# A change to a kernel

A Trainium2 kernel in raw Bass. Each change is traced through the code before it is run; then its result is given, and at the end why.

## The inputs

From the reference program:

~~~python
D_MODEL = 1024
BATCH = 1
SEQ = 1024
DEPTH = 1
DEC_BATCH = 8
DEC_SEQ = 1
PAST_LEN = 8192
PAGE_SIZE = 128
D_MIX = D_MODEL
D_HGRN = D_MIX // 2
D_S5 = D_MIX - D_HGRN
HGRN_HEAD_DIM = 128
HGRN_HEADS = D_HGRN // HGRN_HEAD_DIM
HGRN_CHUNK = 64
S5_GROUP_CH = 16
S5_GROUPS = D_S5 // S5_GROUP_CH
S5_STATE = 64
D_FF = ((8 * D_MODEL // 3 + 127) // 128) * 128
CONV_W = 3
D_IN_PROJ = 4 * D_HGRN + D_S5
ALPHA = (2 * DEPTH) ** 0.25
BETA = (8 * DEPTH) ** -0.25
LN_EPS = 1e-5
RMS_EPS = 1e-6
F_FLOOR = 1e-20
kernel_name = "hymba_hgrn2_s5_convffn_deepnorm_step"
~~~

The reference program's inputs, by name, type and shape:

~~~text
x_prompt: float32 [1, 1024, 1024]
x_sample: float32 [8, 1, 1024]
state_hgrn: float32 [1, 8, 4, 128, 128]
state_s5_re: float32 [1, 8, 32, 64]
state_s5_im: float32 [1, 8, 32, 64]
cache_ffn_conv: float32 [1, 8, 2, 5632]
w_in: float32 [1, 1024, 2560]
hgrn_lb_logits: float32 [1, 512]
hgrn_norm_g: float32 [1, 128]
s5_lambda_re: float32 [1, 32, 64]
s5_lambda_im: float32 [1, 32, 64]
s5_log_dt: float32 [1, 32]
s5_b_re: float32 [1, 32, 64, 16]
s5_b_im: float32 [1, 32, 64, 16]
s5_c_re: float32 [1, 32, 16, 64]
s5_c_im: float32 [1, 32, 16, 64]
s5_d: float32 [1, 512]
w_glu: float32 [1, 512, 512]
w_out: float32 [1, 1024, 1024]
ln1_g: float32 [1, 1024]
ln1_b: float32 [1, 1024]
w_ffn_up: float32 [1, 1024, 5632]
ffn_conv_w: float32 [1, 3, 5632]
ffn_conv_b: float32 [1, 5632]
w_ffn_down: float32 [1, 2816, 1024]
ln2_g: float32 [1, 1024]
ln2_b: float32 [1, 1024]
~~~

## The kernel

This version passes the check below. Parts that the changes do not touch are left out, as marked.

~~~python
import concourse.bass as bass
from concourse import mybir
from contextlib import ExitStack
F32 = mybir.dt.float32
F32R = mybir.dt.float32r
ALU = mybir.AluOpType
ACT = mybir.ActivationFunctionType
P = 128
D = 1024
KD = D // P
TP = 1024
NS = 8
T = TP + NS
NB = 3
CW = T // NB
# ... lines 16 to 20 left out
G = 32
# ... lines 22 to 32 left out
PARTS = [(0, 4), (4, 4), (8, 4), (12, 4), (16, 6)]
NK = max(n for _, n in PARTS[:-1])
# ... lines 35 to 40 left out
PI_SAFE = 3.1415925
# ... lines 42 to 44 left out
LAST = [(m, b) for m in range(2) for b in range(NB)] + [(m, b) for b in range(NB) for m in range(2, KD)]
HELD = 2 * NB
ACT_LEVEL = 6
HB = CH // 2
# ... lines 49 to 54 stand in the diff
def unit_of(kind, h):
    return F_N + 3 * h + kind
DIRECT = (14, 15)
def rows_of(n):
# ... lines 59 to 87 left out
        last = len(rows_of(n)) - 1
# ... lines 89 to 112 left out
        elif step in ("a+", "b+"):
# ... lines 114 to 118 left out
        elif step in ("kt", "kv", "o"):
            o.append((step, h - 1))
        elif step in ("f0", "f1", "f2"):
# ... lines 122 to 157 left out
        elif step in ("zh", "zl"):
# ... lines 159 to 239 left out
        elif s[0] in parts:
# ... lines 241 to 261 left out
    for q, (j0, nk) in enumerate(PARTS[1:]):
# ... lines 263 to 303 left out
    before, user = {}, {}
# ... lines 305 to 313 left out
class Lane:
    def __init__(self, eng, own):
        self.eng, self.own, self.count, self.last = eng, own, {}, None
    def __call__(self, ins, event=None, by=1):
        if isinstance(event, tuple):
            ins.then_inc(event[0], by)
            self.last = event
            return event
        sem = self.own if event is None else event
# ... lines 323 to 325 left out
        self.last = (sem, self.count[key])
        return self.last
    def sync(self, token=None):
        token = token or self.last
        if token:
            self.eng.wait_ge(*token)
def layer(nc, xT, w_units, w_v, w_glu, w_out, w_up, w_dn, s5q, s5p, dskip, lbl, normg, lnp, convp, s0, cache_old,
          yT, hp, s5st, cache_new, hs, cache_row0):
    ctx = ExitStack()
    with ctx:
        def sb(name, shape, dt=F32, c=ctx):
            return c.enter_context(nc.sbuf_tensor(name, shape, dt))
        def sem(name):
            return ctx.enter_context(nc.semaphore(name))
# ... lines 340 to 348 left out
        ones_ln = sb("ones_ln", [P, P])
        eps_rms, eps_ln = sb("eps_rms", [P, 1]), sb("eps_ln", [P, 1])
        lb, oml, lbt = sb("lb", [P, HEADS]), sb("oml", [P, HEADS]), sb("lbt", [P, 3, HEADS])
        ng, ln_sb = sb("ng", [P, 1]), sb("ln_sb", [P, 4, KD])
        psum = ctx.enter_context(nc.psum_tensor("psum", [P, 8, 512], F32))
# ... lines 354 to 363 left out
        lam = sb("lam", [P, 3, G // 2], F32, pa)
# ... lines 365 to 378 left out
        sm = sb("sm", [P, 28, G // 2], F32, pa)
# ... lines 380 to 411 left out
        R = sb("R", [P, KD, T])
# ... lines 413 to 419 left out
        AH, AL = sb("AH", [P, NK, T], F32R), sb("AL", [P, NK, T], F32R)
        TH = sb("TH", [P, 4, KH, QW], F32R)
        RS = sb("RS", [P, T])
        sqacc = RS[:, 0:2 * CW].rearrange("p (i n) -> p i n", i=2)
# ... lines 424 to 429 left out
        hb = [sb(f"hb{i}", [P, T]) for i in range(2)]
# ... lines 431 to 438 left out
        def sems(names):
            return (sem(x) for x in names.split())
        def two(name):
            return [sem(f"{name}{i}") for i in range(2)]
        loaded = two("loaded")
        hi_done, lo_done = sems("hi_done lo_done")
        mm_done = sem("mm_done")
# ... lines 446 to 452 stand in the diff
        x_hi, x_lo = sems("x_hi x_lo")
# ... lines 454 to 460 stand in the diff
        sf_ready, sq_ready, rms_e, o_full, o_out = sems("sf_ready sq_ready rms_e o_full o_out")
        vs_out, vb_in, sn_ready = sems("vs_out vb_in sn_ready")
        dg_used = sem("dg_used")
        ab_rows_in = [sem(f"ab_rows_in{i}") for i in range(HEADS)]
        g_hi, g_lo = sems("g_hi g_lo")
        z_ready, z_hi, z_lo, m_hi, m_lo = sems("z_ready z_hi z_lo m_hi m_lo")
        stage_in = [sem(f"stage_in{m}") for m in range(KD - 2)]
        wo_hi, wo_lo, out_done, out_evac = sems("wo_hi wo_lo out_done out_evac")
        acc1, mean1, xc1, sq1, sq1_low, sq_high = sems("acc1 mean1 xc1 sq1 sq1_low sq_high")
        sq1_all, sq2_all = sems("sq1_all sq2_all")
        var1, rstd1, t1, x1_hi, x1_lo, y_out = sems("var1 rstd1 t1 x1_hi x1_lo y_out")
        last_done, last_evac = sems("last_done last_evac")
# ... lines 473 to 478 stand in the diff
        w_hi, c_lo, w_lo, w_sum = sems("w_hi c_lo w_lo w_sum")
        tile_done, group_done, down_done, piece, mix = sems("tile_done group_done down_done piece mix")
        h_full = two("h_full")
        rs_out = [sem(f"rs_out{i}") for i in range(4)]
        down_evac = sem("down_evac")
        r_saved = two("r_saved")
        t_sum, t_hi, t_lo = sems("t_sum t_hi t_lo")
        block = ctx.enter_context(nc.Block())
        def banks(slot):
            return psum[:, 3 * slot:3 * slot + 3, 0:CW]
# ... lines 489 to 511 left out
        def blk(b):
            return slice(CW * b, CW * b + CW)
        def evacuated_last(m, b):
            return last_evac, LAST.index((m, b)) + 1
        def square(n):
# ... lines 517 to 522 stand in the diff
            i = int(x[2]) - 1
            return raw[int(x[1]) - 1][:, HW * i:HW * i + HW]
        def in_raw(n):
            return loaded[n % 2], 16 * (n // 2 + 1)
# ... lines 527 to 533 left out
        def staged(m):
            return (RS[:, :], ub[0][:, 2:2 + T], ub[1][:, 2:2 + T], hb[1][:, :])[STAGE[m]]
# ... lines 536 to 579 left out
        def _(sp):
# ... lines 581 to 584 left out
            def load_x(k):
                if k >= X_BUFS:
                    sp.wait_ge(x_lo, k - X_BUFS + 1)
                sp.dma_start(xb[k % X_BUFS], xT[k]).then_inc(row_in[k], 16)
# ... lines 589 to 592 left out
            def load_u(c):
                sp.wait_ge(st_out[c % 3], 16 * (c // 3 + 1))
                if c == 0:
                    sp.wait_ge(consts, 1)
# ... lines 597 to 609 left out
            sp.dma_start(lam[:, :, :].rearrange("p f n -> p (f n)"), s5q).then_inc(lam_in, 16)
            for k in range(3, X_BUFS):
                load_x(k)
            for src, dst in ((lbl, lbt[:, 0, :]), (normg, ng[:, :]), (lnp, ln_sb[:, :, :])):
                sp.dma_start(dst, src).then_inc(small_in, 16)
            sp.wait_ge(dconsts, 2)
            for r in range(PR):
                sp.dma_start(dk[32 * r:32 * r + 16, :, :], dskip.rearrange("j (c r q) -> r j c q", r=PR, q=2)[r]).then_inc(small_in, 16)
# ... lines 618 to 623 left out
            for k in range(KD):
                if k == X_BUFS:
                    sp.wait_ge(x_lo, KD)
                sp.dma_start(V[:, k, :], w_v[k]).then_inc(row_in[k], 16)
            sp.dma_start(XS[:, :, :], xT[:, :, TP:T].rearrange("k p n -> p k n")).then_inc(xs_in, 16)
            sp.dma_start(cache_row0, cache_old[:, 1, :]).then_inc(y_out, 16)
            for step in ORDER:
# ... lines 631 to 642 left out
                elif kind == "s5_d" and step[2] == 0:
                    sp.wait_ge(k_ready, 2 * (c + 1))
# ... lines 645 to 713 left out
                elif kind == "res_load":
# ... lines 715 to 717 left out
                    for m in range(KD):
                        sp.dma_start(R[:, m, :], xT[m]).then_inc(row_in[m], 16)
# ... lines 720 to 730 left out
            def weights_in(w):
# ... lines 732 to 736 left out
                else:
                    j0, nk = PARTS[j]
# ... lines 739 to 772 left out
            for b0, b1 in ((0, 2), (2, NB)):
                sp.wait_ge(x1_hi, KD * b1)
                for m in range(KD):
                    sp.dma_start(rscr[m][:, CW * b0:CW * b1], R[:, m, CW * b0:CW * b1]).then_inc(r_saved[b0 // 2], 16)
            for (kind, j), before, nxt in zip(STAGES[1:], STAGES, STAGES[2:] + [None]):
# ... lines 778 to 810 left out
                else:
# ... lines 812 to 815 left out
                    sp.wait_ge(group_done, group_count(JT - 1, GROUPS[-1][0]))
                    for m in range(KD):
                        if m >= 4:
                            weights_in(("last", j, m))
# ... lines 820 to 830 stand in the diff
            sp.wait_ge(hp_saved, 16 * HEADS)
            sp.wait_ge(hs_saved, 16 * HEADS)
            for s in range(2):
                sp.wait_ge(cache_out[s], 16 * JT)
        @block.scalar
        def _(act):
# ... lines 837 to 840 left out
            def split_hi(n, count, slot, width):
# ... lines 842 to 844 left out
                me(act.activation(wh[slot][:, 0:width], raw[slot][:, 0:width], ACT.Copy), hi_done)
            def out_hi(m):
                act.wait_ge(stage_in[m - 2], 16)
                act.wait_ge(*freed(("kv", HEADS - 1, 1)))
                me(act.activation(WOH[m - 2][:, :], WOR[m - 2][:, :], ACT.Copy), wo_hi)
            for k in range(KD):
                act.wait_ge(row_in[k], 16)
                me(act.activation(XH[:, k, :], xb[k % X_BUFS], ACT.Copy), x_hi)
                if k == 0:
                    act.wait_ge(w0_in, 16)
                    me(act.activation(wh[0][:, half_w[0]], raw[0][:, half_w[0]], ACT.Copy), w0_hi)
                if k == 1:
                    act.wait_ge(loaded[0], 16)
# ... lines 858 to 865 stand in the diff
                return psum[:, 6 + b, :], (free[b], k + 1)
            for step in ORDER:
                kind, c = step[0], step[1]
                if kind == "unit":
# ... lines 870 to 873 left out
                    if c < GLU_N:
# ... lines 875 to 886 left out
                        if c < F_N:
                            for b in range(NB):
                                nn = min(CW, TP - b * CW) // L
                                me(act.activation(dst[:, 0:TP].rearrange("p (t n) -> p n t", t=L)[:, 43 * b:43 * b + nn, :],
                                                  psum[:, 3 * s + b, 0:nn * L].rearrange("p (n t) -> p n t", t=L), ACT.Copy))
                            me(act.activation(dst[:, TP:T], psum[:, 3 * s + 2, CW - NS:CW], ACT.Copy), evacuated(c))
# ... lines 893 to 895 left out
                        else:
                            me(act.activation(b3(dst), banks(s), ACT.Copy), evacuated(c))
# ... lines 898 to 966 left out
                elif kind == "o":
# ... lines 968 to 973 left out
                    me(act.activation(O[:, TP:T], ps[:, 0:NS], ACT.Copy), fr)
                    me.sync()
                    for b in range(NB):
                        me(act.activation(KTQ[:, blk(b)], O[:, blk(b)], ACT.Square), sq_ready)
                    exp_and_ln()
                    held["exp_and_ln"] = True
                elif kind == "ms":
# ... lines 981 to 985 left out
                    me(act.activation(KTQ[:, blk(b)], ps[:, 0:CW], ACT.Ln, bias=eps_rms[:, :]), fr)
                    me.sync()
                    me(act.activation(KTQ[:, blk(b)], KTQ[:, blk(b)], ACT.Exp, scale=-0.5), rms_e)
                elif kind == "gelu":
# ... lines 990 to 992 left out
                    me(act.activation(XH[:, c, 0:TP].rearrange("p (n t) -> p n t", t=L), ys[c][:, NS:NS + NL, :], ACT.Copy))
                    me(act.activation(XH[:, c, TP:T], ys[c][:, 0:NS, 0], ACT.Copy), g_hi)
                elif kind == "mix":
                    act.wait_ge(mm_done, OUT_N)
                    if c < HEADS - 1:
                        act.wait_ge(ab_rows_in[c], 16 * (GC + 1))
                        me(act.activation(XH[:, c, :], zb[c], ACT.Copy), m_hi)
                    else:
                        b = step[2]
                        act.wait_ge(o_full, NB * c + b + 1)
                        me(act.activation(XH[:, c, blk(b)], O[:, blk(b)], ACT.Copy), m_hi)
                elif kind == "wv":
                    for k in range(KD):
                        act.wait_ge(row_in[k], 32)
# ... lines 1007 to 1018 stand in the diff
            def hi(w):
                kind, j, x = w
                for u in BEFORE[w]:
                    if u == ("tile", 0, 0) or u == ("tile", 0, 1):
# ... lines 1023 to 1039 left out
                act.activation(dst, src, ACT.Copy).then_inc(w_hi, 1)
            def layer_norm1():
# ... lines 1042 to 1044 left out
                for b in range(NB):
                    for m in range(KD):
                        act.wait_ge(xc1, KD * b + m + 1)
                        n = KD * b + m - SQ_SLOTS
                        if n >= 0:
                            act.wait_ge(*square_used(n))
                        me(act.activation(square(KD * b + m), R[:, m, blk(b)], ACT.Square), sq1)
# ... lines 1052 to 1068 left out
            def evacuate_tile(j, s):
# ... lines 1070 to 1079 left out
                act.activation(b3(ub[s][:, 2:2 + T]), banks(s), ACT.Copy).then_inc(u_full, 1)
                act.activation(b3(hb[s][:, :]), banks(s), ACT.Identity, scale=cp[s][:, 2:3], bias=cp[s][:, 3:4]).then_inc(h_full[s], 1)
            def take(j, name, group, s, b, bank):
                act.wait_ge(group_done, group_count(j, group))
                act.wait_ge(conv_done, 2 * (j - 1) + s + 1)
                act.activation(ubq(s, b), psum[:, bank, 0:QW], ACT.Copy).then_inc(piece, 1)
            def tap(j, s):
# ... lines 1087 to 1094 left out
                act.activation(hb[s][:, :], ub[s][:, 2:2 + T], ACT.Identity, scale=cp[s][:, 2:3], bias=cp[s][:, 3:4]).then_inc(h_full[s], 1)
            def silu(j):
                act.wait_ge(conv_done, 2 * j + 2)
                act.activation(hb[1][:, :], hb[1][:, :], ACT.Silu).then_inc(silu_done, 1)
            def gated_hi(j):
# ... lines 1100 to 1103 left out
                act.activation(gated("H", j - PARTS[q][0]), a_row(j), ACT.Copy).then_inc(a_hi, 1)
            def high(x):
                act.wait_ge(t_sum, T_SUMS.index(x) + 1)
                if x[:2] in ("T1", "T4"):
                    act.wait_ge(tile_done, 2 * (PLAIN - 1))
                act.activation(t_high(x), t_sums(x), ACT.Copy).then_inc(t_hi, 1)
            for s in range(2):
                evacuate_tile(0, s)
            for (kind, j), before, nxt in zip(STAGES[1:], STAGES, STAGES[2:] + [None]):
# ... lines 1113 to 1195 left out
                else:
                    act.wait_ge(group_done, group_count(JT - 1, GROUPS[-1][0]))
                    gated_hi(held_row)
                    for m in range(2, KD):
# ... lines 1200 to 1203 left out
                        n = PARTS[j][1] * P
                        act.activation(XH[:, m, 0:n], raw[m % 2][:, 0:n], ACT.Copy).then_inc(w_hi, 1)
            exp_and_ln()
            for s in range(2):
# ... lines 1208 to 1241 stand in the diff
            def split_lo(n, slot, width):
                pool.wait_ge(hi_done, n + 1)
                me(pool.tensor_tensor(wl[slot][:, 0:width], raw[slot][:, 0:width], wh[slot][:, 0:width].bitcast(F32), ALU.subtract), lo_done)
            me(pool.memset(ident[:, :], 0.0))
            me.sync()
            me(pool.affine_select(out=ident[:, :], in_=ident[:, :], compare_op=ALU.not_equal, fill=1.0, base=0,
# ... lines 1248 to 1254 left out
            me(pool.affine_select(out=wide_masks[:, 0, :], in_=wide_masks[:, 0, :], compare_op=ALU.not_equal, fill=1.0, base=0,
                                  pattern=[[-1, P]], channel_multiplier=1))
            for l, hh in enumerate(LEVELS[:ACT_LEVEL - 1]):
# ... lines 1258 to 1260 left out
                me(pool.affine_select(out=v, in_=v, compare_op=ALU.is_ge, fill=0.0, base=0,
                                      pattern=[[-2 * hh, P // (2 * hh)], [0, hh]], channel_multiplier=1))
                me.sync()
                me(pool.affine_select(out=v, in_=v, compare_op=ALU.is_ge, fill=0.0, base=hh - 1,
                                      pattern=[[2 * hh, P // (2 * hh)], [0, hh]], channel_multiplier=-1),
                   consts if l == ACT_LEVEL - 2 else None)
# ... lines 1267 to 1279 left out
            def add_squares_x1(b, m):
# ... lines 1281 to 1284 left out
                pool.tensor_tensor(a, square(KD * b) if m == 1 else a, square(KD * b + m), ALU.add).then_inc(sq1_low, 1)
            for b in range(NB):
                acc = hb[1][:, blk(b)]
                top = KD - 1 if b < NB - 1 else KD - 2
                for m in range(1, top + 1):
# ... lines 1290 to 1295 left out
                    summed = me(pool.tensor_tensor(acc, R[:, 0, blk(b)] if m == 1 else acc, R[:, m, blk(b)], ALU.add),
                                acc1 if m == top else None)
                    if b and m == 2:
# ... lines 1299 to 1301 left out
                        pool.wait_ge(sq_high, 2 * b)
                        pool.tensor_tensor(sqacc[:, 0, :], sqacc[:, 0, :], sqacc[:, 1, :], ALU.add).then_inc(sq1_all, 1)
            for k in range(1, 5):
                add_squares_x1(NB - 1, k)
            def lo(w):
# ... lines 1307 to 1314 left out
                pool.tensor_tensor(dst, src, high.bitcast(F32), ALU.subtract).then_inc(w_lo, 1)
# ... lines 1316 to 1322 left out
            def add_squares(b, m):
                pool.wait_ge(sq2, KD * b + m + 1)
                a = sqacc[:, 0, :]
                if m == 1 and b:
                    pool.wait_ge(var2, b)
                pool.tensor_tensor(a, square(KD * b) if m == 1 else a, square(KD * b + m), ALU.add).then_inc(sq_used, 1)
# ... lines 1329 to 1335 stand in the diff
                        me.sync(summed)
                    summed = me(pool.tensor_tensor(acc, R[:, 0, blk(b)] if m == 1 else acc, R[:, m, blk(b)], ALU.add),
                                racc2 if m == top else None)
                    if b and m == 3 - b:
                        for k in range(1, 5):
# ... lines 1341 to 1346 stand in the diff
                w_h, w_l = wh[slot][:, k * P:(k + 1) * P], wl[slot][:, k * P:(k + 1) * P]
                for p_, (w, x) in enumerate(((w_h, xh), (w_h, xl), (w_l, xh))):
                    ins = nc.tensor.matmul(psum[:, 3 * slot + b, 0:CW], w, x[:, k, blk(b)],
                                           start=(first and p_ == 0), stop=(last and p_ == 2))
                return ins
            def products(slot, k, xh, xl, first, last, needs=((), (), ())):
                w_h, w_l = wh[slot][:, k * P:(k + 1) * P], wl[slot][:, k * P:(k + 1) * P]
                for p_, (w, x) in enumerate(((w_h, xh), (w_h, xl), (w_l, xh))):
                    for event in needs[p_]:
                        pe.wait_ge(*event)
                    for b in range(NB):
                        ins = nc.tensor.matmul(psum[:, 3 * slot + b, 0:CW], w, x[:, k, CW * b:CW * b + CW],
                                               start=(first and p_ == 0), stop=(last and p_ == 2))
                return ins
            class Use:
                def __init__(self, name):
# ... lines 1363 to 1365 left out
                    self.ps = psum[:, 6 + self.b, :]
                def done(self, ins):
                    ins.then_inc(fill[self.b], 1)
            def out_rows(i, rows):
                m, b = OUTS[i]
                for k in rows:
                    w_h, w_l = (w[m - 2][:, k * P:(k + 1) * P] for w in (WOH, WOL))
                    for p_, (w, x) in enumerate(((w_h, XH), (w_h, XL), (w_l, XH))):
                        last = nc.tensor.matmul(psum[:, out_bank(i), 0:CW], w, x[:, k, blk(b)],
# ... lines 1375 to 1379 left out
            pe.wait_ge(dconsts, 1)
            for i in range(WARM):
                nc.tensor.matmul(psum[:, 5, 0:P], ones_rms[:, :], ones_ln[:, :], start=True, stop=True)
            for step in ORDER:
# ... lines 1384 to 1414 left out
                elif kind == "values":
# ... lines 1416 to 1419 left out
                    for k in range(KD):
                        if c == NC:
                            pe.wait_ge(row_in[k], 32)
# ... lines 1423 to 1431 left out
                elif kind == "s5_k":
                    pe.wait_ge(ca_ready, c + 1)
# ... lines 1434 to 1443 left out
                elif kind == "s5_w":
                    pe.wait_ge(wb_ready, c + 1)
# ... lines 1446 to 1572 left out
            def mean_x1(b):
# ... lines 1574 to 1576 left out
                if b < NB - 1:
                    nc.tensor.matmul(psum[:, 6, 0:CW], ones_ln[:, :], hb[1][:, blk(b)], start=True, stop=True).then_inc(mean1, 1)
# ... lines 1579 to 1581 left out
                nc.tensor.matmul(psum[:, 6, 0:CW], ones_ln[:, :], R[:, KD - 1, blk(b)], start=False, stop=True).then_inc(mean1, 1)
            def variance_x1(b):
                if b < NB - 1:
# ... lines 1585 to 1587 left out
                    nc.tensor.matmul(psum[:, 7, 0:CW], ones_ln[:, :], sqacc[:, 0, :], start=True, stop=True).then_inc(var1, 1)
# ... lines 1589 to 1592 left out
                pe.wait_ge(sq_high, 2 * (b + 1))
                nc.tensor.matmul(psum[:, 7, 0:CW], ones_ln[:, :], sqacc[:, 1, :], start=False, stop=True).then_inc(var1, 1)
# ... lines 1595 to 1654 left out
            def up_pair(j, before):
                e = j - PLAIN
                for name, combo in GROUPS:
# ... lines 1658 to 1688 left out
                    if e == 0 and product_of in ("P4", "P5", "P6", "P7"):
                        x = {"P4": "T4", "P5": "T1", "P6": "T2", "P7": "T3"}[product_of] + name[2]
                        pe.wait_ge(t_lo, T_PARTS.index(x) + 1)
# ... lines 1692 to 1698 left out
            def down(q, before):
                j0, nk = PARTS[q]
                for m in range(KD):
                    pe.wait_ge(*low_done(("down", q, m)))
                    if m == 0:
                        pe.wait_ge(a_lo, j0 + nk)
# ... lines 1705 to 1709 left out
                    for k in range(nk):
                        for b in range(NB):
                            last = three(3 * (m % 2) + b, (wh[m % 4], wl[m % 4]), k, AH[:, k, blk(b)], AL[:, k, blk(b)], k == 0, k == nk - 1)
# ... lines 1713 to 1720 left out
            q, (j0, nk) = len(PARTS) - 1, PARTS[-1]
            def group(i, ks):
                m, b = LAST[i]
                bank = LAST_BANKS[i % HELD]
                for k in ks:
                    r = slice(k * P, (k + 1) * P)
                    w_h, w_l = (wh[m][:, r], wl[m][:, r]) if m < 2 else (XH[:, m, r], XL[:, m, r])
                    for p_, (w, x) in enumerate(((w_h, "H"), (w_h, "L"), (w_l, "H"))):
                        last = nc.tensor.matmul(psum[:, bank, 0:CW], w, gated(x, k)[:, blk(b)],
                                                start=(k == 0 and p_ == 0), stop=(k == nk - 1 and p_ == 2))
                if k == nk - 1:
                    last.then_inc(last_done, 1)
            def mean(b):
# ... lines 1734 to 1740 stand in the diff
                pe.wait_ge(*evacuated_last(KD - 1, b))
                nc.tensor.matmul(psum[:, 6, 0:CW], ones_ln[:, :], R[:, KD - 1, blk(b)], start=False, stop=True).then_inc(mean2, 1)
            def variance(b):
                pe.wait_ge(sq2_all, b + 1)
                if b:
                    pe.wait_ge(rstd2, b)
                nc.tensor.matmul(psum[:, 7, 0:CW], ones_ln[:, :], sqacc[:, 0, :], start=True, stop=True).then_inc(var2, 1)
            for i in range(HELD):
# ... lines 1749 to 1756 left out
                group(i, range(NK))
            for k in range(NK, nk):
                pe.wait_ge(a_lo, j0 + k + 1)
                for i in range(HELD):
                    group(i, [k])
            for i in range(HELD, len(LAST)):
                m, b = LAST[i]
# ... lines 1764 to 1785 stand in the diff
            me = Lane(dve, dve_own)
            TT, TS, STT = dve.tensor_tensor, dve.tensor_scalar, dve.scalar_tensor_tensor
            def use(name):
                b, k = USES[name]
                dve.wait_ge(fill[b], k + 1)
                return psum[:, 6 + b, :], (free[b], k + 1)
            me(dve.memset(ones_rms[:, :], 1.0 / P))
            me(dve.memset(ones_ln[:, :], 1.0 / D), dconsts)
            me(dve.memset(eps_rms[:, :], RMS_EPS))
            me(dve.memset(dk[:, :, :], 0.0))
            me(dve.memset(psum[:, 6:8, 0:P], 0.0))
            me(dve.memset(eps_ln[:, :], LN_EPS), dconsts)
            def do(ins, event=None):
                me(ins, event)
                me.sync()
            def S(i):
                return sm[:, i, :]
            def powers(A, top):
                m, n = 1, A.shape[2]
                while m < top:
                    w = min(m, top - m)
                    src = A[:, :, :, 1:1 + w]
                    f = [A[:, i, :, m:m + 1].unsqueeze(1).to_broadcast([P, 2, n, w]) for i in range(2)]
                    u_ = [x[:, 0:2 * n * w].rearrange("p (i r n) -> p i r n", i=2, r=n) for x in (ta5, tb5)]
                    me(TT(u_[0], src, f[0], ALU.mult))
                    do(TT(u_[1], src, f[1], ALU.mult))
                    me(TT(A[:, 0, :, m + 1:m + 1 + w], u_[0][:, 0], u_[1][:, 1], ALU.subtract))
# ... lines 1813 to 1823 stand in the diff
                do(STT(S(9), S(10), -TWO_PI_2, S(9), ALU.mult, ALU.add))
                do(STT(S(9), S(10), -TWO_PI_3, S(9), ALU.mult, ALU.add))
                me(TS(S(4), S(9), PI_SAFE, -PI_SAFE, ALU.min, ALU.max))
# ... lines 1827 to 1835 stand in the diff
                me(dve.memset(PW[:, 0, :, 0], 1.0))
                me(dve.memset(PW[:, 1, :, 0], 0.0))
                me(dve.memset(E[:, 0, :, 0], 1.0))
                me(dve.memset(E[:, 1, :, 0], 0.0))
                me(TT(S(14), S(8), S(8), ALU.mult))
                do(TT(S(15), lim, lim, ALU.mult))
                ar, ai = PW[:, 0, :, 1], PW[:, 1, :, 1]
                me(TS(S(13), ar, -1.0, None, ALU.add))
                do(TT(S(14), S(14), S(15), ALU.add))
                me(dve.reciprocal(S(14), S(14)))
                me(TT(S(15), S(13), S(8), ALU.mult))
                me(TT(S(16), ai, lim, ALU.mult))
                me(TT(S(17), ai, S(8), ALU.mult))
                do(TT(S(18), S(13), lim, ALU.mult))
                me(TT(S(15), S(15), S(16), ALU.add))
                do(TT(S(17), S(17), S(18), ALU.subtract))
                me(TT(S(5), S(17), S(14), ALU.mult))
                do(TT(S(4), S(15), S(14), ALU.mult))
                x, y = cos, sin
                for i in range(3):
                    ox, oy = S(19 + 2 * i), S(20 + 2 * i)
                    me(TT(S(25), x, x, ALU.mult))
                    me(TT(S(26), y, y, ALU.mult))
                    do(TT(S(27), x, y, ALU.mult))
                    me(TT(ox, S(25), S(26), ALU.subtract))
                    do(TS(oy, S(27), 2.0, None, ALU.mult))
                    x, y = ox, oy
                powers(PW[:, :, :, :], L)
            def split(dst, src, hi):
                return TT(dst, src, hi.bitcast(F32), ALU.subtract)
            for k in range(KD):
# ... lines 1867 to 1869 left out
                    dve.wait_ge(w0_hi, 1)
                    me(split(wl[0][:, half_w[0]], raw[0][:, half_w[0]], wh[0][:, half_w[0]]), w0_lo)
                if 1 <= k <= 2:
                    dve.wait_ge(hi_done, k)
# ... lines 1874 to 1881 stand in the diff
            me.sync()
            me(TT(lb[:, :], lbt[:, 2, :], lbt[:, 2, :], ALU.subtract))
            me.sync()
            me(TS(oml[:, :], lb[:, :], -1.0, 1.0, ALU.mult, ALU.add))
            def s5_prep(c):
# ... lines 1887 to 1892 left out
                for i, (x, y) in enumerate(((bre, bim), (bim, bre))):
                    me(TT(t0[i], x, bc(S(4)), ALU.mult))
                    me(TT(t1[i], y, bc(S(5)), ALU.mult))
# ... lines 1896 to 1898 left out
                me(TT(bb[0][:, :, :], t0[0], t1[0], ALU.subtract))
                do(TT(bb[1][:, :, :], t0[1], t1[1], ALU.add))
# ... lines 1901 to 1904 left out
                do(TT(u1, bj(cim), bt(PWv[:, 1]), ALU.mult))
                do(TT(CA[0][:, :, :, :], u0, u1, ALU.subtract))
                me(TT(u0, bj(cre), bt(PWv[:, 1]), ALU.mult))
                do(TT(u1, bj(cim), bt(PWv[:, 0]), ALU.mult))
                do(STT(CA[1][:, :, :, :].rearrange("p r t j -> p (r t j)"), ta5[:, 0:PR * (L + 1) * 16], -1.0,
                       tb5[:, 0:PR * (L + 1) * 16], ALU.mult, ALU.subtract), ca_ready)
# ... lines 1911 to 1913 left out
                if c == 0:
                    dve.wait_ge(consts, 1)
# ... lines 1916 to 2079 left out
            for step in ORDER:
# ... lines 2081 to 2100 left out
                elif kind == "level":
                    if first_level:
                        dve.wait_ge(consts, 2)
# ... lines 2104 to 2135 left out
                elif kind == "unit" and c >= OUT_N:
                    m = c - OUT_N
                    dve.wait_ge(mm_done, c + 1)
                    dve.wait_ge(row_in[m], 48)
                    me(STT(b3(R[:, m, :]), b3(R[:, m, :]), ALPHA, banks(c % 2), ALU.mult, ALU.add), evacuated(c))
            def evacuate(i):
                m, b = OUTS[i]
                dve.wait_ge(out_done, i + 1)
                dve.wait_ge(row_in[m], 48)
# ... lines 2145 to 2150 left out
            def add_squares(b):
                a = sqacc[:, 1, :]
                for m in (6, 7):
                    dve.wait_ge(sq1, KD * b + m + 1)
                    if m > 6:
                        dve.wait_ge(sq_high, 2 * b + 1)
# ... lines 2157 to 2193 left out
            def low(x):
                dve.wait_ge(t_hi, T_PARTS.index(x) + 1)
                dve.tensor_tensor(t_low(x), t_sums(x), t_high(x).bitcast(F32), ALU.subtract).then_inc(t_lo, 1)
# ... lines 2197 to 2228 left out
            def low_up(j, x):
# ... lines 2230 to 2232 left out
                TT(half(wl, i), src, half(wh, i).bitcast(F32), ALU.subtract).then_inc(c_lo, 1)
            def gated_lo(j):
                dve.wait_ge(a_hi, j + 1)
                k = j - PARTS[part_of(j)][0]
                TT(gated("L", k), a_row(j), gated("H", k).bitcast(F32), ALU.subtract).then_inc(a_lo, 1)
            def conv(j, s):
# ... lines 2239 to 2243 left out
                STT(h_[:, TP:T], w[:, 12:20], w[:, 1:2], h_[:, TP:T], ALU.mult, ALU.add).then_inc(h0_ready, 1)
                dve.wait_ge(h0_ready, 2 * j + s + 1)
                STT(h_[:, 0:TP], u_[:, 0:TP], w[:, 0:1], h_[:, 0:TP], ALU.mult, ALU.add)
                STT(h_[:, TP:T], w[:, 4:12], w[:, 0:1], h_[:, TP:T], ALU.mult, ALU.add).then_inc(conv_done, 1)
            def gate(j):
# ... lines 2249 to 2251 left out
                TT(a_row(j), hb[0][:, :], hb[1][:, :], ALU.mult).then_inc(a_ready, 1)
            def c11(j, p):
                dve.wait_ge(group_done, group_count(j, f"P2{p}"))
                dve.wait_ge(piece, piece_count(j, f"P1{p}"))
                TT(ubq(0, 2 * p), ubq(0, 2 * p), psum[:, p, 0:QW], ALU.add).then_inc(mix, 1)
            def c22(j, p):
                dve.wait_ge(group_done, group_count(j, f"P7{p}"))
                dve.wait_ge(piece, piece_count(j, f"U4{p}"))
                TT(ubq(1, 2 * p + 1), ubq(1, 2 * p + 1), psum[:, 3 + p, 0:QW], ALU.add).then_inc(mix, 1)
            def c21(j, p):
                dve.wait_ge(group_done, group_count(j, f"P4{p}"))
                dve.wait_ge(piece, piece_count(j, f"U2{p}"))
                TT(ubq(1, 2 * p), ubq(1, 2 * p), psum[:, 3 + p, 0:QW], ALU.add).then_inc(mix, 1)
            combine_rows(0, 0)
            conv(0, 0)
            for (kind, j), before, nxt in zip(STAGES[1:], STAGES, STAGES[2:] + [None]):
# ... lines 2268 to 2331 left out
                elif kind == "down":
                    conv(before[1], 1)
                    for m in range(KD):
# ... lines 2335 to 2337 left out
                        if j == 0:
                            STT(r, r, ALPHA, banks(m % 2), ALU.mult, ALU.add).then_inc(down_evac, 1)
# ... lines 2340 to 2359 left out
            def center(b):
                dve.wait_ge(mean2, b + 1)
                for m in range(KD):
                    dve.wait_ge(*evacuated_last(m, b))
                    me(TT(R[:, m, blk(b)], R[:, m, blk(b)], psum[:, 6, 0:CW], ALU.subtract), xc2)
            def add_last_squares(b):
                a = sqacc[:, 1, :]
                if b:
                    dve.wait_ge(var2, b)
                for m in (6, 7):
                    dve.wait_ge(sq2, KD * b + m + 1)
                    if m > 6:
                        dve.wait_ge(sq_high, 2 * (NB + b) + 1)
                    TT(a, square(KD * b + 5) if m == 6 else a, square(KD * b + m), ALU.add).then_inc(sq_high, 1)
            def scale(b, ms=range(KD)):
                dve.wait_ge(rstd2, b + 1)
# ... lines 2376 to 2382 stand in the diff
                if (m, b) == (3, 1):
                    center(0)
                elif (m, b) == (5, 1):
                    add_last_squares(0)
                elif (m, b) == (6, 1):
                    scale(0, range(3))
                elif (m, b) == (7, 1):
                    scale(0, range(3, KD))
# ... lines 2391 to 2404 stand in the diff
def _layout(x_prompt, x_sample, state_hgrn, state_s5_re, state_s5_im, cache_ffn_conv, w_in, hgrn_lb_logits, hgrn_norm_g,
            s5_lambda_re, s5_lambda_im, s5_log_dt, s5_b_re, s5_b_im, s5_c_re, s5_c_im, s5_d, w_glu, w_out, ln1_g, ln1_b,
            w_ffn_up, ffn_conv_w, ffn_conv_b, w_ffn_down, ln2_g, ln2_b):
    import numpy as np
# ... lines 2409 to 2454 left out
~~~

## The check

Each version is built for the chip and then run in the instruction-level simulator with its race detector on. The run must end, and the outputs must be finite and agree with the reference within bounds. A version can fail by a data race, a semaphore race, a deadlock, NaN or inf, wrong values, a read of memory that it has not written, or a refusal by the build. The simulator fills memory that was never written with NaN and refuses most reads of bytes that still belong to an earlier tile.

## Change 1, to the kernel above

~~~diff
--- before.py
+++ after.py
@@ -49,6 +49,13 @@
 SB = CH // 4
 LAST_BANKS = [3 * m + b for m, b in LAST[:HELD]]
 SQ_SLOTS = 6
+END = NB - 1
+SHIFT_OF = 6
+END_SQUARES = (6, 0, 1, 2, 3, 4, 5, 7)
+END_POOL = (0, 1)
+END_ACT = (2, 0, 3, 1, 4)
+END_DVE = (5, 6, 7)
+POOL_SCALED = (6, 7)
 LOW_AFTER = 2
 OUTS = [(m, b) for b in range(NB) for m in range(2, KD)]
 AHEAD = [*range(HEADS, KD), *range(HEADS - 1)]
@@ -446,7 +453,7 @@
         evac = two("evac")
         fill, free = two("fill"), two("free")
         act_own, dve_own, pool_own = sems("act_own dve_own pool_own")
-        small_in, consts, dconsts, lbd, lbe = sems("small_in consts dconsts lbd lbe")
+        small_in, consts, dconsts = sems("small_in consts dconsts")
         xs_in, ks_out = sem("xs_in"), sem("ks_out")
         row_in = [sem(f"row_in{i}") for i in range(KD)]
         w0_in, w0_hi, w0_lo = sems("w0_in w0_hi w0_lo")
@@ -454,7 +461,8 @@
         wv_hi, wv_lo, x_used = sems("wv_hi wv_lo x_used")
         st_out = [sem(f"st_out{i}") for i in range(3)]
         prm_in, (lam_in, u_in, t_in) = two("prm_in"), sems("lam_in u_in t_in")
-        p_dt, p_e, p_ang, p_sin, wb_ready, ca_ready, k_ready = sems("p_dt p_e p_ang p_sin wb_ready ca_ready k_ready")
+        param_asked, param_done = sems("param_asked param_done")
+        wb_ready, ca_ready, k_ready = sems("wb_ready ca_ready k_ready")
         h5_ready, ys_out, s5_full, s5_out = sems("h5_ready ys_out s5_full s5_out")
         fq_in, (sg_in, s0_in, hp_saved, hs_saved) = two("fq_in"), sems("sg_in s0_in hp_saved hs_saved")
         sig_done, sg_done, kf_ready, qp_ready, lv_ready = sems("sig_done sg_done kf_ready qp_ready lv_ready")
@@ -473,6 +481,7 @@
         racc2, mean2, xc2, sq2, sq_used = sems("racc2 mean2 xc2 sq2 sq_used")
         var2, rstd2, t2, y_ready = sems("var2 rstd2 t2 y_ready")
         y_last = sem("y_last")
+        rest_act, t2_pool = sems("rest_act t2_pool")
         cp_in, cache_out = two("cp_in"), two("cache_out")
         halo, u_full, h0_ready, conv_done, silu_done = sems("halo u_full h0_ready conv_done silu_done")
         a_ready, a_hi, a_lo = sems("a_ready a_hi a_lo")
@@ -517,6 +526,8 @@
             if n >= KD * (NB - 1) + SQ_SLOTS:
                 return hb[1][:, blk(n % KD - SQ_SLOTS)]
             return ub[n % SQ_SLOTS // NB][:, blk(n % NB)]
+        end_mean = hb[0][:, blk(0)]
+        end_square = hb[1][:, blk(END)]
         def half(buf, slot):
             return buf[slot // 2][:, HW * (slot % 2):HW * (slot % 2) + HW]
         def raw_half(x):
@@ -820,11 +831,11 @@
                         sp.dma_start(R[:, m, :], rscr[m]).then_inc(row_in[m], 16)
                     store_cache(JT - 1)
             for b in range(NB):
-                for m in range(KD):
-                    if b == NB - 1 and m >= KD - 2:
-                        sp.wait_ge(y_last, m - KD + 3)
+                for n, m in enumerate(range(KD) if b < END else END_ACT + END_DVE):
+                    if b == END and m in END_DVE:
+                        sp.wait_ge(y_last, END_DVE.index(m) + 1)
                     else:
-                        sp.wait_ge(y_ready, KD * b + m + 1)
+                        sp.wait_ge(y_ready, KD * b + n + 1)
                     sp.dma_start(yT[m][:, blk(b)], R[:, m, blk(b)]).then_inc(y_out, 16)
             sp.wait_ge(y_out, 16 * (KD * NB + 1))
             sp.wait_ge(s5_out, 16 * HEADS)
@@ -858,8 +869,8 @@
                     me(act.activation(wh[0][:, half_w[1]], raw[0][:, half_w[1]], ACT.Copy), hi_done)
                 if k == 2:
                     split_hi(1, 1, 1, KD * P)
-            act.wait_ge(lbd, 1)
-            me(act.activation(lbt[:, 1, :], lbt[:, 1, :], ACT.Exp), lbe)
+            act.wait_ge(param_asked, 1)
+            me(act.activation(lbt[:, 1, :], lbt[:, 1, :], ACT.Exp), param_done)
             def use(name):
                 b, k = USES[name]
                 act.wait_ge(fill[b], k + 1)
@@ -1007,12 +1018,12 @@
                         me(act.activation(WVH[:, k, :], V[:, k, :], ACT.Copy), wv_hi)
                 elif kind == "s5_param":
                     act.wait_ge(lam_in, 16)
-                    me(act.activation(sm[:, 0, :], lam[:, 2, :], ACT.Exp), p_dt)
-                    act.wait_ge(p_e, 1)
+                    me(act.activation(sm[:, 0, :], lam[:, 2, :], ACT.Exp), param_done)
+                    act.wait_ge(param_asked, 2)
                     me(act.activation(sm[:, 2, :], sm[:, 1, :], ACT.Exp))
                     me(act.activation(sm[:, 3, :], sm[:, 1, :], ACT.Exp, scale=float(L)))
-                    act.wait_ge(p_ang, 1)
-                    me(act.activation(sm[:, 6:8, :], sm[:, 4:6, :], ACT.Sin), p_sin)
+                    act.wait_ge(param_asked, 3)
+                    me(act.activation(sm[:, 6:8, :], sm[:, 4:6, :], ACT.Sin), param_done)
             def square_used(n):
                 b, m = n // KD, n % KD
                 return (sq1_low, 4 * b + max(m, 1)) if m < 5 else (sq_high, 2 * b + max(m - 5, 1))
@@ -1208,34 +1219,50 @@
                 act.wait_ge(cache_out[s], 16 * JT)
             act.wait_ge(a_lo, JT)
             def squares(b):
-                for m in range(KD):
-                    act.wait_ge(xc2, KD * b + m + 1)
-                    n = KD * b + m - SQ_SLOTS
+                for i, m in enumerate(range(KD) if b < END else END_SQUARES):
+                    if b == END and m >= SHIFT_OF:
+                        act.wait_ge(*evacuated_last(m, b))
+                    else:
+                        act.wait_ge(xc2, KD * b + m + 1)
+                    n = KD * b + i - SQ_SLOTS
                     if 0 <= n < KD * (NB - 1) and n % KD < 5:
                         act.wait_ge(sq_used, 4 * (n // KD) + max(n % KD, 1))
                     elif 0 <= n < KD * (NB - 1):
                         act.wait_ge(sq_high, 2 * (NB + n // KD) + max(n % KD - 5, 1))
-                    me(act.activation(square(KD * b + m), R[:, m, blk(b)], ACT.Square), sq2)
+                    me(act.activation(square(KD * b + i), R[:, m, blk(b)], ACT.Square), sq2)
             def inverse(b):
                 act.wait_ge(var2, b + 1)
                 me(act.activation(hb[0][:, blk(b)], psum[:, 7, 0:CW], ACT.Ln, bias=eps_ln[:, :]))
                 me.sync()
                 me(act.activation(hb[0][:, blk(b)], hb[0][:, blk(b)], ACT.Exp, scale=-0.5), rstd2)
-            def affine(b):
-                for m in range(KD if b < NB - 1 else KD - 2):
-                    act.wait_ge(t2, KD * b + m + 1)
-                    me(act.activation(R[:, m, blk(b)], R[:, m, blk(b)], ACT.Identity,
-                                      scale=ln_sb[:, 2, m:m + 1], bias=ln_sb[:, 3, m:m + 1]), y_ready)
+            def affine(b, m):
+                me(act.activation(R[:, m, blk(b)], R[:, m, blk(b)], ACT.Identity,
+                                  scale=ln_sb[:, 2, m:m + 1], bias=ln_sb[:, 3, m:m + 1]), y_ready)
             squares(0)
             inverse(0)
-            affine(0)
+            for m in range(KD):
+                act.wait_ge(t2, m + 1)
+                affine(0, m)
             squares(1)
             inverse(1)
-            affine(1)
-            act.wait_ge(mean2, NB - 1)
-            squares(2)
-            inverse(2)
-            affine(2)
+            for m in range(KD - len(POOL_SCALED)):
+                act.wait_ge(t2, KD + m + 1)
+                affine(1, m)
+            act.wait_ge(mean2, END)
+            squares(END)
+            act.wait_ge(mean2, NB + 1)
+            me(act.activation(end_square, psum[:, 0, 0:CW], ACT.Square), rest_act)
+            me(act.activation(end_mean, psum[:, 0, 0:CW], ACT.Copy), rest_act)
+            inverse(END)
+            for i, m in enumerate(POOL_SCALED):
+                act.wait_ge(t2_pool, i + 1)
+                affine(1, m)
+            for m in END_ACT:
+                if m in END_POOL:
+                    act.wait_ge(t2_pool, len(POOL_SCALED) + END_POOL.index(m) + 1)
+                else:
+                    act.wait_ge(t2, 2 * KD - len(POOL_SCALED) + m - len(END_POOL) + 1)
+                affine(END, m)
         @block.gpsimd
         def _(pool):
             me = Lane(pool, pool_own)
@@ -1329,7 +1356,7 @@
                 pool.wait_ge(sq_used, 4 * b + m)
             for b in range(NB):
                 acc = hb[1][:, blk(b)]
-                top = KD - 2 if b else KD - 1
+                top = (KD - 1, KD - 2, SHIFT_OF - 1)[b]
                 for m in range(1, top + 1):
                     pool.wait_ge(*evacuated_last(m, b))
                     if m > 1:
@@ -1341,6 +1368,27 @@
                             add_squares(b - 1, k)
                         pool.wait_ge(sq_high, 2 * (NB + b))
                         pool.tensor_tensor(sqacc[:, 0, :], sqacc[:, 0, :], sqacc[:, 1, :], ALU.add).then_inc(sq2_all, 1)
+            pool.wait_ge(rstd2, END)
+            for m in POOL_SCALED:
+                pool.wait_ge(xc2, KD + m + 1)
+                pool.tensor_tensor(R[:, m, blk(1)], R[:, m, blk(1)], hb[0][:, blk(1)], ALU.mult).then_inc(t2_pool, 1)
+            pool.wait_ge(var2, END)
+            a = sqacc[:, 0, :]
+            for i in range(1, 4):
+                pool.wait_ge(sq2, KD * END + i + 1)
+                if i > 1:
+                    me.sync(summed)
+                summed = me(pool.tensor_tensor(a, square(KD * END) if i == 1 else a, square(KD * END + i), ALU.add),
+                            sq2_all if i == 3 else None)
+            pool.wait_ge(rest_act, 2)
+            off = {}
+            for m in END_POOL:
+                pool.wait_ge(xc2, KD * END + m + 1)
+                off[m] = me(pool.tensor_tensor(R[:, m, blk(END)], R[:, m, blk(END)], end_mean, ALU.subtract))
+            pool.wait_ge(rstd2, NB)
+            for m in END_POOL:
+                me.sync(off[m])
+                pool.tensor_tensor(R[:, m, blk(END)], R[:, m, blk(END)], hb[0][:, blk(END)], ALU.mult).then_inc(t2_pool, 1)
         @block.tensor
         def _(pe):
             def product(slot, k, xh, xl, b, first, last):
@@ -1734,7 +1782,7 @@
                 pe.wait_ge(racc2, b + 1)
                 if b:
                     pe.wait_ge(xc2, KD * b)
-                if b == 0:
+                if b == 0 or b == END:
                     nc.tensor.matmul(psum[:, 6, 0:CW], ones_ln[:, :], hb[1][:, blk(b)], start=True, stop=True).then_inc(mean2, 1)
                     return
                 nc.tensor.matmul(psum[:, 6, 0:CW], ones_ln[:, :], hb[1][:, blk(b)], start=True, stop=False)
@@ -1764,22 +1812,30 @@
                 if b == 0:
                     pe.wait_ge(*low_done(("last", q, m)))
                 pe.wait_ge(last_evac, i - HELD + 1)
-                if (m, b) in ((2, 2), (5, 2)):
-                    group(i, range(2))
-                    (mean if m == 2 else variance)(1)
-                    group(i, range(2, nk))
+                if (m, b) in ((2, 2), (5, 2), (6, 2)):
+                    cut = 2 if m == 2 else NK
+                    group(i, range(cut))
+                    if m == 2:
+                        mean(1)
+                    elif m == 5:
+                        variance(1)
+                    else:
+                        mean(END)
+                    group(i, range(cut, nk))
                 else:
                     group(i, range(nk))
                 if (m, b) == (3, 1):
                     mean(0)
                 elif (m, b) == (6, 1):
                     variance(0)
-            mean(NB - 1)
-            pe.wait_ge(rstd2, NB - 1)
-            for m in range(KD - 3):
-                pe.wait_ge(sq2, KD * (NB - 1) + m + 1)
-                nc.tensor.matmul(psum[:, 7, 0:CW], ones_ln[:, :], square(KD * (NB - 1) + m), start=(m == 0), stop=False)
-            pe.wait_ge(sq_high, 4 * NB)
+            for m in range(SHIFT_OF, KD):
+                pe.wait_ge(*evacuated_last(m, END))
+                last = nc.tensor.matmul(psum[:, 0, 0:CW], ones_ln[:, :], R[:, m, blk(END)], start=(m == SHIFT_OF), stop=(m == KD - 1))
+            last.then_inc(mean2, 1)
+            pe.wait_ge(rstd2, END)
+            pe.wait_ge(sq2_all, 3)
+            nc.tensor.matmul(psum[:, 7, 0:CW], ones_ln[:, :], sqacc[:, 0, :], start=True, stop=False)
+            pe.wait_ge(sq_high, 4 * NB + 2)
             nc.tensor.matmul(psum[:, 7, 0:CW], ones_ln[:, :], sqacc[:, 1, :], start=False, stop=True).then_inc(var2, 1)
         @block.vector
         def _(dve):
@@ -1813,11 +1869,11 @@
                     do(TT(A[:, 1, :, m + 1:m + 1 + w], u_[0][:, 1], u_[1][:, 0], ALU.add))
                     m *= 2
             def s5_angle():
-                dve.wait_ge(p_dt, 1)
+                dve.wait_ge(param_done, 2)
                 dve.wait_ge(lam_in, 16)
                 do(TS(S(8), lam[:, 0, :], -1e-4, None, ALU.min))
                 me(TT(S(9), lam[:, 1, :], S(0), ALU.mult))
-                do(TT(S(1), S(8), S(0), ALU.mult), p_e)
+                do(TT(S(1), S(8), S(0), ALU.mult), param_asked)
                 do(TS(S(10), S(9), INV_TWO_PI, ROUND, ALU.mult, ALU.add))
                 do(TS(S(10), S(10), ROUND, None, ALU.subtract))
                 do(STT(S(9), S(10), -TWO_PI_1, S(9), ALU.mult, ALU.add))
@@ -1827,9 +1883,9 @@
                 do(TS(S(11), S(9), 1.5707963267948966, None, ALU.add))
                 do(TS(S(12), S(11), 3.141592653589793, -6.283185307179586, ALU.is_gt, ALU.mult))
                 do(TT(S(11), S(11), S(12), ALU.add))
-                do(TS(S(5), S(11), PI_SAFE, -PI_SAFE, ALU.min, ALU.max), p_ang)
+                do(TS(S(5), S(11), PI_SAFE, -PI_SAFE, ALU.min, ALU.max), param_asked)
             def s5_param():
-                dve.wait_ge(p_sin, 1)
+                dve.wait_ge(param_done, 3)
                 lim, sin, cos, mag = lam[:, 1, :], S(6), S(7), S(2)
                 me(TT(PW[:, 0, :, 1], mag, cos, ALU.mult))
                 me(TT(PW[:, 1, :, 1], mag, sin, ALU.mult))
@@ -1874,8 +1930,8 @@
                     part = half_w[1] if k == 1 else slice(0, KD * P)
                     me(split(wl[k - 1][:, part], raw[k - 1][:, part], wh[k - 1][:, part]), lo_done)
             dve.wait_ge(small_in, 16 * (3 + PR))
-            me(TT(lbt[:, 1, :], lbt[:, 0, :], lbt[:, 0, :], ALU.subtract), lbd)
-            dve.wait_ge(lbe, 1)
+            me(TT(lbt[:, 1, :], lbt[:, 0, :], lbt[:, 0, :], ALU.subtract), param_asked)
+            dve.wait_ge(param_done, 1)
             me(dve.reciprocal(lbt[:, 2, :], lbt[:, 1, :]))
             me.sync()
             me(TT(lbt[:, 2, :], lbt[:, 2, :], lbt[:, 1, :], ALU.mult))
@@ -2376,7 +2432,22 @@
                 for m in ms:
                     dve.wait_ge(xc2, KD * b + m + 1)
                     me(TT(R[:, m, blk(b)], R[:, m, blk(b)], hb[0][:, blk(b)], ALU.mult), t2)
+            def shift(m, event=None):
+                r = R[:, m, blk(END)]
+                return me(STT(r, psum[:, 6, 0:CW], -KD / SHIFT_OF, r, ALU.mult, ALU.add), event)
+            shifted = {}
             for i, (m, b) in enumerate(LAST):
+                if (m, b) == (SHIFT_OF, END):
+                    dve.wait_ge(mean2, NB)
+                    for n in range(SHIFT_OF, KD):
+                        dve.wait_ge(row_in[n], 64)
+                        shifted[n] = shift(n)
+                if (m, b) == (KD - 1, END):
+                    for n in range(SHIFT_OF):
+                        dve.wait_ge(*evacuated_last(n, END))
+                        shift(n, xc2)
+                if b == END and m >= SHIFT_OF:
+                    me.sync(shifted[m])
                 dve.wait_ge(last_done, i + 1)
                 dve.wait_ge(row_in[m], 64)
                 me(TT(R[:, m, blk(b)], R[:, m, blk(b)], psum[:, LAST_BANKS[i % HELD], 0:CW], ALU.add), last_evac)
@@ -2391,14 +2462,32 @@
                     center(1)
                 elif (m, b) == (3, 2):
                     add_last_squares(1)
-                elif (m, b) == (4, 2):
-                    scale(1)
-            center(NB - 1)
-            add_last_squares(NB - 1)
-            scale(NB - 1)
-            for m in range(KD - 2, KD):
-                dve.wait_ge(t2, KD * (NB - 1) + m + 1)
-                r = R[:, m, blk(NB - 1)]
+                elif (m, b) == (5, 2):
+                    scale(1, range(KD - len(POOL_SCALED)))
+            a = sqacc[:, 1, :]
+            base = 2 * (NB + END)
+            dve.wait_ge(var2, END)
+            for n in range(3):
+                dve.wait_ge(sq2, KD * END + n + 6)
+                if n:
+                    dve.wait_ge(sq_high, base + n)
+                TT(a, a if n else square(KD * END + 4), square(KD * END + n + 5), ALU.add).then_inc(sq_high, 1)
+            dve.wait_ge(rest_act, 1)
+            dve.wait_ge(sq_high, base + 3)
+            STT(a, end_square, -float(KD), a, ALU.mult, ALU.add).then_inc(sq_high, 1)
+            later = [m for m in range(KD) if m not in END_POOL]
+            off = {}
+            for m in later:
+                r = R[:, m, blk(END)]
+                off[m] = me(TT(r, r, psum[:, 0, 0:CW], ALU.subtract))
+            dve.wait_ge(rstd2, NB)
+            for m in later:
+                me.sync(off[m])
+                r = R[:, m, blk(END)]
+                me(TT(r, r, hb[0][:, blk(END)], ALU.mult), t2)
+            for m in END_DVE:
+                dve.wait_ge(t2, 2 * KD - len(POOL_SCALED) + later.index(m) + 1)
+                r = R[:, m, blk(END)]
                 me(TS(r, r, ln_sb[:, 2, m:m + 1], ln_sb[:, 3, m:m + 1], ALU.mult, ALU.add), y_last)
 _OUTS = [((KD, P, T), "yT"), ((HEADS, P, P), "hp"), ((HEADS, P, 2, PR, NS + 1), "s5st"),
          ((2 * JT, P, 2 + NS), "cache_new"), ((NS, HEADS, P, P), "hs"), ((NS, 2 * FF), "cache_row0")]
~~~

### Trace

1. Hunks in order.
- Constants: END=2, SHIFT_OF=6, END_SQUARES, END_POOL, END_ACT, END_DVE, POOL_SCALED.
- Semaphores: `lbd lbe p_dt p_e p_ang p_sin` give way to `param_asked param_done`; `rest_act t2_pool` are new, a net fall of two.
- Views: `end_mean = hb[0][:, blk(0)]`, `end_square = hb[1][:, blk(2)]`.
- SP: store order and waits for block 2.
- ACT: merged parameter waits; new square order; two reads of bank 0; affine split.
- Pool: `top` 5 for block 2; scales rows 6, 7 of block 1; sums squares 16 to 19; subtracts `end_mean` from rows 0, 1 of block 2 and scales them.
- PE: `mean(END)` moves inside group (6,2); new sum in bank 0; new variance waits.
- DVE: `shift`, merged waits, new tail.

2. Merged semaphores. `param_asked` is raised only by DVE (lbt, `S(1)`, `S(5)`: 1, 2, 3), `param_done` only by ACT (lbt Exp, `sm[:,0]` Exp, Sin: 1, 2, 3). Both lbt steps precede the ORDER loops, and ACT's first increment needs `param_asked>=1`, which the x-split work reaches without parameters. The place where `s5_angle` is called is left out. Each count has one producer on a strict FIFO queue, so each wait names one instruction.

3. Arithmetic. Let S6 and S2 be the sums of rows 0–5 and 6–7 over 128 partitions. Bank 6 holds p = S6/1024; c = (8/6)p = S6/768 is taken from every row. Bank 0 holds d = (S2 − 256c)/1024. The mean of shifted values is (S6+S2)/1024 − c = (768c + S2 − 1024c)/1024 = d. Variance: (Σ squares − 8·128·d²)/1024 = E[x²] − d². Both identities hold.

4. Bank 6. LAST indices: (2,1)=12, (7,1)=17, (2,2)=18, (5,2)=21, (6,2)=22, (7,2)=23. `mean(END)` waits `racc2>=3` (pool rows to 5, needing `last_evac>=22`, from group 21, issued earlier) and `xc2>=16`, so `center(1)` has left bank 6. `mean2`: 1, 2, 3 at `mean(END)`, 4 at the bank 0 sum. DVE's `shift` waits `mean2>=NB`=3. The open group 22 uses `LAST_BANKS[4]`=4, so the `start=True` in bank 6 clears none of its bits.

5. Deadlock in the loop? DVE at i=21 runs `scale(1, range(6))`, waiting `rstd2>=2`. This needs `variance(1)` inside group 21, hence `sq2_all>=2`, raised by pool at b=2, m=1 after `sq_high>=10` from `add_last_squares(1)` at i=19. Pool's m=1 sum needs only `last_evac>=6`. All precede i=21; no cycle forms.

6. Shifting rows 0–5 in place against pool's reads of them: `mean2>=3` follows `racc2>=3`, pool's last sum, which is chained by `me.sync(summed)`. Rows 6, 7 are shifted after `row_in>=64` and evacuated after `me.sync(shifted[m])`. `xc2` runs 17 to 22; ACT waits 16+m+1 for m≤5, pool waits 17 and 18. These match.

7. Square slots for block 2. n=16..21 map to `ub[1]` blk1, blk2, `ub[0]` blk0..2, `ub[1]` blk0; n=22, 23 map to `hb[1]` blk0, blk1. Reuse waits: i=0..2 give `sq_used` 6, 7, 8; i=3..5 give `sq_high` 9, 9, 10, as before. `hb[1]` blk1 was read by `mean(1)`, covered by `act.wait_ge(mean2, END)`. Pool reads 16–19 at `sq2` 18–20; DVE reads 20–23 at `sq2` 22–24. All eight are summed once. Both accumulators are rewritten only after `var2>=2`.

8. Counts. `sq_high`: base 10, three adds reach 13, the STT 14 = 4·3+2. `sq2_all` reaches 3 at pool's i=3. In `Lane`, that call counts only the lane's own increments of `sq2_all`, and the `summed` token of that call is not waited on by a printed line. `t2`: 8, then 14, then `later`=[2..7] gives 15–20. ACT for m=2,3,4 waits 14+m−1 = 15, 16, 17; DVE for 5,6,7 waits 18, 19, 20. `t2_pool`: 1, 2 for block 1, 3, 4 for rows 0, 1. `y_ready`: block 1 still in row order 9–16, since rows 6, 7 come before block 2; 17–21 follow END_ACT as SP expects. `y_last` 1–3 follows END_DVE.

9. Bank 0 write. Its last group is 18; the PE waits `last_evac>=23` before the new `start=True` matmul, so DVE's read at i=18 is finished.

10. Bank 0 readers: can ACT's reads meet DVE's? ACT issues the Square (`rest_act` 1), then the Copy (`rest_act` 2), both reading `psum[:, 0, 0:CW]`. DVE waits only `rest_act>=1`, runs one STT, then reads bank 0 in six subtracts. The DVE waits before them are `var2>=2`, `sq2>=24`, `sq_high>=13`, `rest_act>=1`; none follows the Copy. Pool waits `rest_act>=2`, but nothing from pool reaches DVE here, and `rstd2>=3` is waited only after the subtracts. The Trainium skill, page PSUM — Partial Sum Buffer, states that a ScalarE read and a VectorE read of one bank and quadrant at once raise a collision, reads against reads included. The STT takes roughly as long as the Copy, so overlap is near but not certain; the order is missing either way.

11. `end_square` overwrites `hb[1]` blk2: pool's sum there was read by `mean(END)`, done before `mean2>=4`. `end_mean` overwrites the block 0 inverse: its readers `scale(0)` finished at `t2>=8`, waited by ACT.

12. Subtracts on block 2 against earlier readers of R. ACT squares are covered by `sq2>=24` for DVE and by `rest_act>=2` for pool; PE's reads of rows 6, 7 by `mean2>=4` through `rest_act`. DVE's own last writes reach it through the `sq2` chain. Pool's block 1 scaling waits `rstd2>=2` and `xc2` 15, 16; the squares of those rows precede `inverse(1)`.

13. Tail cycle? `inverse(END)` needs `var2>=3`, from `sq2_all` 3 and `sq_high` 14, each needing only ACT work issued earlier. Bank 7 reuse waits `rstd2>=2`. Operands: pool touches SBUF only; each new DVE op has one PSUM input; `ub` and `hb` are matmul-free where new, bank 0's moving operand is fp32 R.

14. Weighing. Counts, arithmetic and liveness close. One gap stays open on the printed lines: ACT's Copy of bank 0 and DVE's first subtract from bank 0 have no order between them. That pool alone takes the SBUF copy while DVE waits on count 1 leaves a read-read bank conflict; whether the detector flags two reads, the Trainium skill does not say. The forecast is a PSUM bank conflict on bank 0, with a pass as the alternative.

Verdict before the run: it fails with a data race (chance of passing: 40 in 100).

### Result

The version failed with a data race.

~~~text
PsumBankConflict: PSUM bank conflict (core 0): DVE READ(psum) and the earlier Activation READ(psum) both use PSUM bank 0, partitions 0-31, and nothing orders them: the earlier instruction is Activation instruction #826 and engine DVE is only synchronized with Activation instructions through #825.
Prior Instruction I-3274 : ACT Activation out=[dt.float32@hb0_set:[[1032, 128], [1, 344]]] in=[dt.float32@psum_set:[[4096, 128], [1, 344]], 0, 1, 0] func=ActivationFunctionType.Copy  update:S[rest_act]++1
Current Instruction I-16402 : DVE TensorTensor out=[dt.float32@R_set+2752:[[8256, 128], [1, 344]]] in=[dt.float32@R_set+2752:[[8256, 128], [1, 344]], dt.float32@psum_set:[[4096, 128], [1, 344]]] op=AluOpType.subtract  update:S[dve_own]++1
~~~

## Trying a fix

Step 10 found this fault: I-3274, Activation #826, is the Copy of bank 0 into `end_mean`, `rest_act` count 2. DVE's count-1 wait covers only the Square, #825, so subtract I-16402 is unordered against the Copy. DVE must wait for count 2.

~~~diff
--- before.py
+++ after.py
@@ -2473,5 +2473,5 @@
                     dve.wait_ge(sq_high, base + n)
                 TT(a, a if n else square(KD * END + 4), square(KD * END + n + 5), ALU.add).then_inc(sq_high, 1)
-            dve.wait_ge(rest_act, 1)
+            dve.wait_ge(rest_act, 2)
             dve.wait_ge(sq_high, base + 3)
             STT(a, end_square, -float(KD), a, ALU.mult, ALU.add).then_inc(sq_high, 1)
~~~

Count 2 follows the Copy, so both ACT reads of bank 0 finish before the DVE subtracts begin. ACT issues the Copy before `inverse(END)`, and its wait on `mean2` does not depend on these DVE steps, so no cycle forms. No count or space changes. The remaining risk is a fault in the last steps, after the point where the first run stopped; the printed counts there agree, so a pass is likely. Chance of passing: 88 in 100.

The patched version passed the check.

The pass confirms that count 2 supplies the missing order, and the steps after the subtracts, which the first run never reached, raised nothing. The patched version was not run on a chip. It cures the fault and keeps the change, but adds more order than needed: the STT reads `end_square`, so count 1 served it, and its overlap with the Copy is given up. A wait for count 2 just before the subtracts would order them equally; this run did not test that.

## Why change 1 failed

The deciding rule is in the Trainium skill, page PSUM — Partial Sum Buffer: two engines may not use one bank and quadrant at once, reads against reads included. Before the change, DVE was the only reader of bank 0 in these closing steps, and block 2's mean was read from bank 6 by DVE alone, so no order against ACT was needed. The outputs on a chip would be at risk when the two reads overlap: that page reports status 1004 and mostly wrong data for colliding readers (not run for this kernel).

The trace in hindsight. Step 13 is false in one phrase, "each new DVE op has one PSUM input": only `shift` and the six subtracts read PSUM, while the sums of squares, the STT on `end_square`, the multiplies by `hb[0]` and the `TS` read none. At most one is what the code shows, so that check still holds. Step 10 decided it, by listing DVE's waits before the subtracts. The result settles step 14's doubt: the detector flags two unordered reads of one bank by different engines. Step 10's doubt about actual overlap in time stays open, since the message reports missing order only. The patched version keeps the other changed lines, so the counts of steps 4 to 8 drew no failure in the simulator. Step 2 rested on the left-out call of `s5_angle`, and step 8's remark on `Lane` on left-out lines of that class.

To carry over. When a change gives a PSUM bank an access on a second engine, list every access to that bank on both engines and check that each pair that shares a quadrant is ordered, one way or the other. Where a wait must follow several accesses, its count must cover the last of those, not the first; two reads need this order as well.
